# A change to a kernel

A Trainium2 kernel in raw Bass. Each change is traced through the code before it is run; then its result is given, and at the end why.

## The inputs

From the reference program:

~~~python
D_MODEL = 1024
BATCH = 1
SEQ = 256
DEPTH = 2
N_HEADS = 16
HEAD_DIM = D_MODEL // N_HEADS
D_FF = 4 * D_MODEL
N_A_LAYERS = DEPTH // 2
N_B_LAYERS = DEPTH - N_A_LAYERS
MOBA_BLOCK = 256
MOBA_TOPK = 3
MOBA_Q_CHUNK = 16
FOX_Q_BLOCK = 128
RMS_EPS = 1e-6
NEG_INF = -1e30
DEPTH_2 = 1
EXPAND = 2
D_MIX = EXPAND * D_MODEL
D_SSD = D_MIX // 2
D_MLA = D_MIX - D_SSD
SSD_HEAD_DIM = 64
SSD_HEADS = D_SSD // SSD_HEAD_DIM
SSD_GROUPS = 2
SSD_HPG = SSD_HEADS // SSD_GROUPS
SSD_STATE = 128
CONV_WIDTH = 4
CHUNK = 128
MLA_HEADS = 8
QK_NOPE = 64
QK_ROPE = 32
QK_DIM = QK_NOPE + QK_ROPE
V_HEAD = D_MLA // MLA_HEADS
Q_LORA = 384
KV_LORA = 256
ROPE_THETA = 10000.0
Q_BLOCK = 128
D_FF_2 = 2816
N_MOD = 9
EPS = 1e-6
D_CONV = D_SSD + 2 * SSD_GROUPS * SSD_STATE
IN_WIDTHS = (D_SSD, D_SSD, SSD_GROUPS * SSD_STATE, SSD_GROUPS * SSD_STATE,
             SSD_HEADS, Q_LORA, KV_LORA, QK_ROPE)
D_IN_PROJ = sum(IN_WIDTHS)
IN_SPLITS = tuple(int(v) for v in np.cumsum(IN_WIDTHS)[:-1])
def setup_inputs(seed=0):
    out = dict(first_inputs(seed))
    for name, value in second_inputs(seed + 1).items():
        if name != "x":
            out[name + "_2"] = value
    return out
def setup_inputs(seed=0):
    import zlib
    import numpy as np
    out = dict(_drawn_inputs(seed))
    spreads = {}
    factors = {'attn_norm': 8.0,
     'kv_norm': 8.0,
     'mlp_norm': 3.275,
     'final_norm': 2.708,
     'conv_b_2': 7.442,
     'd_skip_2': 7.442,
     'ssd_norm_w_2': 3.302,
     'q_norm_w_2': 8.0,
     'kv_norm_w_2': 3.142,
     'mla_norm_w_2': 3.257,
     'norm_ffn2_2': 3.438}
    for name, (base, spread) in spreads.items():
        noise = np.random.default_rng([zlib.crc32(name.encode()), seed]).standard_normal(out[name].shape)
        drawn = base * np.exp(spread * noise) if base else spread * noise
        out[name] = __import__('jax').numpy.asarray(drawn.astype(out[name].dtype))
    for name, factor in factors.items():
        out[name] = (out[name] * factor).astype(out[name].dtype)
    return out
~~~

## The kernel

This version passes the check below. Parts that the changes do not touch are left out, as marked.

~~~python
import itertools
from contextlib import ExitStack
import numpy as np
import concourse.bass as bass
from concourse import mybir
ALU = mybir.AluOpType
ACT = mybir.ActivationFunctionType
AX_X = mybir.AxisListType.X
F32 = mybir.dt.float32
F32R = mybir.dt.float32r
I32 = mybir.dt.int32
U32 = mybir.dt.uint32
P = 128
S = 256
TT = S // P
D = 1024
CT = D // P
H = 16
DH = D // H
F1 = 4096
F2 = 2816
HM = 8
# ... lines 23 to 25 left out
VH = 128
# ... lines 27 to 32 left out
TAILW = 16 + QL + KVL + ROPE
DT0, CQ0, CKV0, KR0 = 0, 16, 16 + QL, 16 + QL + KVL
UNIT = 2048
AW = UNIT // CT
RING = 3
# ... lines 38 to 44 left out
N_MLP = 2 * F1 // AW
# ... lines 46 to 48 left out
U_FFN1 = U_MLP1 + N_MLP
N_FFN = 3 * F2 // AW
U_TAIL = U_FFN1 + N_FFN
# ... lines 52 to 54 left out
U_Z = U_TAIL + 14
U_OUT = U_Z + 4
U_FFN2 = U_OUT + 8
U_END = U_FFN2 + N_FFN
CH1 = F1 // AW
CH2 = F2 // AW
CHUNK0 = {"mlp0": 0, "mlp1": CH1, "ffn1": 2 * CH1, "ffn2": 2 * CH1 + CH2}
MLP_BODY = 3
FFN_BODY = 2
X_BANK = [4, 5, 6, 4, 5, 4]
STAGES = ["attn0", "o0", "mlp0", "kv", "q", "o1", "mlp1", "ffn1", "mix", "lat", "mla", "ssd", "ffn2"]
PAIRS = {s: 3 if s == "lat" else 4 for s in STAGES}
PAIR0 = {s: sum(PAIRS[r] for r in STAGES[:i]) for i, s in enumerate(STAGES)}
TR_STAGES = [s for s in STAGES if s not in ("q", "o0", "o1")]
TR0 = {s: sum(PAIRS[r] for r in TR_STAGES[:i]) for i, s in enumerate(TR_STAGES)}
# ... lines 70 to 75 stand in the diff
PART = {"ffn1": 0, "mix": 1, "ffn2": 2, "out": 3}
ROWS_A = [("attn_norm", 16), ("mlp_norm", 16), ("kv_norm", 8), ("norm_ffn1_2", 8), ("norm_mix_2", 8),
          ("norm_ffn2_2", 8), ("ssd_norm_w_2", 8), ("mla_norm_w_2", 8), ("q_norm_w_2", 3), ("kv_norm_w_2", 2),
          ("c_2", 8), ("conv_b_2", 12)]
ROWS_B = [("b_ada_2", 72), ("conv_w_2", 48)]
COL_A = {n: sum(k for _, k in ROWS_A[:i]) for i, (n, _) in enumerate(ROWS_A)}
# ... lines 82 to 88 left out
def build(nc, t_in, out):
    g = t_in
    with ExitStack() as ctx:
        def sb(name, shape, dt=F32):
            return ctx.enter_context(nc.sbuf_tensor(name, shape, dt))
        def sem(name):
            return ctx.enter_context(nc.semaphore(name))
        raw = sb("raw", [P, RING, UNIT])
        whi = sb("whi", [P, RING, UNIT], F32R)
        wlo = sb("wlo", [P, RING, UNIT], F32R)
        x = sb("x", [P, TT, D])
        xn = sb("xn", [P, TT, D])
        ah = sb("ah", [P, CT, S], F32R)
        al = sb("al", [P, CT, S], F32R)
# ... lines 103 to 138 left out
        ps = ctx.enter_context(nc.psum_tensor("ps", [P, 8, 512], F32))
# ... lines 140 to 168 left out
        tmp2 = wflat[:, 1024:2048].rearrange("p (b n) -> p b n", b=2)
# ... lines 170 to 179 left out
        w_landed = [sem(f"w_landed{r}") for r in range(RING)]
        w_hi = sem("w_hi")
        w_lo = sem("w_lo")
        w_used = sem("w_used")
# ... lines 184 to 201 left out
        x_part = sem("x_part")
# ... lines 203 to 209 left out
        xn_act = sem("xn_act")
        xn_dve = sem("xn_dve")
# ... lines 212 to 218 stand in the diff
        qk_copied = sem("qk_copied")
        tok_copied = sem("tok_copied")
# ... lines 221 to 236 left out
        h_sq = sem("h_sq")
# ... lines 238 to 319 left out
        def slot(n):
            return n % RING
        def w_view(buf, s, kn, n):
            return buf[:, s, 0:kn * n].rearrange("p (c n) -> p c n", c=kn)
        def bank(b, n=512):
# ... lines 325 to 353 left out
        def load_rows(eng, tbl, names, row0):
            for name, k in names:
                v = g[name]
                src = {1: lambda: v.rearrange("(r n) -> r n", n=P),
# ... lines 358 to 360 left out
                eng.dma_start(rows[row0[name]:row0[name] + k, tbl, :], src).then_inc(landed_, 16)
        block = ctx.enter_context(nc.Block())
        @block.sync
        def _(sp):
            for t in range(TT):
                sp.dma_start(x[:, t], g["x"][0, t * P:(t + 1) * P, :]).then_inc(x_landed[t], 16)
            def load(n, s, src, land=None):
                kn, w = src.shape[1], src.shape[2]
                if not isinstance(n, int) or n >= RING:
                    sp.wait_ge(w_lo, n - RING + 1)
                sp.dma_start(w_view(raw, s, kn, w), src).then_inc(w_landed[s], 16)
# ... lines 372 to 411 left out
            def attention(n0, wq, wk, k0, wv, v0):
                for m, u in enumerate(QK_POS):
# ... lines 414 to 416 left out
                    if n0 + u == 0:
                        sp.dma_start(w_view(raw, 0, CT, AW)[:, 0:4], w[:, 0:4, col:col + AW]).then_inc(first_landed, 16)
                        sp.dma_start(w_view(raw, 0, CT, AW)[:, 4:8], w[:, 4:8, col:col + AW]).then_inc(w_landed[0], 16)
# ... lines 420 to 462 left out
            def link(ins):
                n[0] += 1
                ins.then_inc(pstep, 1)
                pool.wait_ge(pstep, n[0])
# ... lines 467 to 507 left out
        def _(act):
            A = nc.scalar
            done = [0]
            def split(n, s, size=UNIT):
                act.wait_ge(w_landed[s], landed(n, s))
                if not isinstance(n, int) or n >= RING:
                    act.wait_ge(w_used, used(n))
                A.activation(whi[:, s, 0:size], raw[:, s, 0:size], ACT.Copy).then_inc(w_hi, 1)
            def landed(n, s):
                if isinstance(n, int):
                    return 16 * (n // RING + 1)
                b, i = n
                return i * 32 + 16 * (b // RING + 1)
            def used(n):
                if isinstance(n, int):
                    return n - RING + 1
                b, i = n
                return i * 6 + (b - RING + 1)
            def splits(upto):
# ... lines 527 to 532 stand in the diff
                        act.wait_ge(x_landed[t], 16)
                    else:
                        act.wait_ge(x_ready, 2 * (j - 1) + t + 1)
                    A.activation(xn[:, t], x[:, t], ACT.Square, accum_out=sums[:, t:t + 1]).then_inc(sq_done, 1)
            def gained(stage_name, dst, gain, shift=None, npairs=4, bank_of=TBANK, ntiles=CT, first=0):
                for j in range(first, npairs):
                    act.wait_ge(tr_done, TR0[stage_name] + j + 1)
                    if stage_name == "q":
                        act.wait_ge(in_ready, PAIR0["kv"] + j + 1)
                    n = min(2, ntiles - 2 * j)
                    for q in range(n):
                        c = 2 * j + q
                        n0 = P if stage_name == "mix" and j == 0 else 0
# ... lines 546 to 556 stand in the diff
                A.activation(xn[:, 1], x[:, 1], ACT.Copy, scale=newt[:, 2, 1:2]).then_inc(xn1_done, 1)
            def gate_copy(k, factor):
                act.wait_ge(gate_ps, k + 1)
                A.activation(gB[:], banks(0, D), ACT.Copy, scale=factor).then_inc(gate_done, 1)
            def part_squares(b, t):
                for v in range(2):
                    cols = slice(512 * v, 512 * v + 512)
                    act.wait_ge(x_part, 4 * b + 2 * t + v + 1)
                    ins = A.activation(fscr[:, 2 * t + v] if b == 0 else xn[:, t, cols], x[:, t, cols], ACT.Square, scale=D ** -0.5,
# ... lines 566 to 576 left out
            def half_gained(gain, shift):
                act.wait_ge(half_tr, 1)
                for c in range(2):
                    ins = A.activation(tmp2[:, 0, c * S:c * S + P], ps[:, TBANK[0], c * S:c * S + P], ACT.Identity,
                                       scale=gain(c), bias=shift(c))
                ins.then_inc(half_hi, 1)
            def part_square(b, t, v):
                cols = slice(512 * v, 512 * v + 512)
                act.wait_ge(x_part, 4 * b + 2 * t + v + 1)
                return A.activation(xn[:, t, cols], x[:, t, cols], ACT.Square, scale=D ** -0.5,
                                    accum_out=sums[:, 2 * t + v:2 * t + v + 1])
            def part_norm(b, ahead=None):
                root_table()
                for t in range(TT):
# ... lines 591 to 600 left out
                    A.activation(xn[:, t, cols], (xn if b == 0 else x)[:, t, cols], ACT.Copy,
                                 scale=newt[:, 2, t:t + 1]).then_inc(xn_act, 1)
            def plain(h0, j, dst):
                act.wait_ge(pv_done, h0 + 4 * (j + 1))
                A.activation(dst.rearrange("p c n -> p (c n)"), bank(4 + j % 2), ACT.Copy).then_inc(in_hi, 1)
# ... lines 606 to 614 left out
            def p_copy(hg, h):
# ... lines 616 to 618 left out
                A.activation(pt[:, h % 2], bank(2 + h % 2, SEG), ACT.Copy).then_inc(p_copied, 1)
            def w_copy(hg, h):
# ... lines 621 to 623 left out
                A.activation(pt4[:, h % 4], bank(2 + h % 2, SEG), ACT.Copy).then_inc(p_copied, 1)
# ... lines 625 to 630 left out
            def conv_tap0(u):
                act.wait_ge(w_used, U_X[u] + 1)
                if u >= 2:
                    act.wait_ge(conv_out, u - 1)
                for q in range(2):
                    c = 2 * u + q
                    ins = A.activation(conv_buf(u)[:, q], ps[:, X_BANK[u], q * S:(q + 1) * S], ACT.Identity,
                                       scale=conv_w(3, c), bias=vA[:, COL_A["conv_b_2"] + c:COL_A["conv_b_2"] + c + 1])
# ... lines 639 to 643 left out
            def kv_copy(half):
                act.wait_ge(w_used, U_KV[half] + 1)
                src = banks(0, 768).rearrange("p (h n) -> p h n", h=4)
                A.activation(ktok[:, 0].rearrange("p (h n) -> p h n", h=HM)[:, 4 * half:4 * half + 4, 0:NOPE],
                             src[:, :, 0:NOPE], ACT.Copy)
                A.activation(vm[:, 0].rearrange("p (h n) -> p h n", h=HM)[:, 4 * half:4 * half + 4],
                             src[:, :, NOPE:192], ACT.Copy).then_inc(mq_tok, 1)
# ... lines 651 to 667 left out
            def tok_copy(idx, b0, dst):
                act.wait_ge(w_used, TOK_END[idx])
                act.wait_ge(r_ready, idx + 1)
                A.activation(dst, banks(b0, dst.shape[1]), ACT.Copy, scale=newt[:, 2, 0:1]).then_inc(tok_copied, 1)
            def chunk(cs, used_units, b, silu, buf):
                cs1 = cs + 1
                act.wait_ge(w_used, used_units)
                if not isinstance(cs, int) or cs > 0:
                    act.wait_ge(h_sq, cs)
                    act.wait_ge(h_hi, cs)
                if silu:
                    A.activation(hr, bank(b), ACT.Silu).then_inc(gated, 1)
                    act.wait_ge(h_sq, cs1)
                    A.activation(hh[:, buf].rearrange("p c n -> p (c n)"), hs, ACT.Copy).then_inc(h_hi, 1)
# ... lines 682 to 697 left out
            def swiglu(n0, c0):
                def body(i):
                    for j in range(FFN_BODY):
# ... lines 701 to 703 left out
                        used = n0 + 3 * (FFN_BODY * i + j) + 1 if isinstance(i, int) and i else up_end(n0, i, j, 3, FFN_BODY)
# ... lines 705 to 729 left out
            A.activation(whi[:, 0, 0:1024], raw[:, 0, 0:1024], ACT.Copy).then_inc(first_hi, 1)
            gained("attn0", ah, col(vA, COL_A, "attn_norm"), first=2)
            act.wait_ge(w_landed[0], 16)
            A.activation(whi[:, 0, 1024:UNIT], raw[:, 0, 1024:UNIT], ACT.Copy).then_inc(w_hi, 1)
# ... lines 734 to 749 left out
            A.activation(wfh[:], wf[:], ACT.Copy).then_inc(wf_hi, 1)
# ... lines 751 to 766 left out
            gained("mlp1", ah, col(vA, COL_A, "mlp_norm", CT), bank_of=O_BANK)
            square(3)
            mlp(U_MLP1, CHUNK0["mlp1"])
            splits(U_FFN1)
            part_norm(PART["ffn1"])
# ... lines 772 to 778 stand in the diff
            part_norm(PART["mix"], mod(1))
            gained("mix", ah, *mod(1))
            splits(U_TAIL + 5)
            act.wait_ge(w_used, TOK_END[2])
            A.activation(tail[:, 0], banks(0, TAILW), ACT.Copy).then_inc(tail_act, 1)
            act.wait_ge(tail_act, 1)
            act.wait_ge(tail_dve, 1)
            for t in range(TT):
                A.activation(xn[:, t, 0:QL], tail[:, t, CQ0:CQ0 + QL], ACT.Square, accum_out=sums[:, t:t + 1])
                ins = A.activation(xn[:, t, QL:QL + KVL], tail[:, t, CKV0:CKV0 + KVL], ACT.Square,
# ... lines 789 to 807 left out
            act.wait_ge(w_used, U_UQ + 2)
            A.activation(qtok[:, 0], banks(0, 768), ACT.Copy).then_inc(mq_tok, 1)
# ... lines 810 to 825 left out
            A.activation(xs[:, 0], banks(0, D), ACT.Copy).then_inc(xs_tok, 1)
            conv_silu(5)
            splits(U_Z + 3)
            act.wait_ge(w_used, U_Z + 2)
# ... lines 830 to 845 left out
            A.activation(rowc[0:H], rowf[0:H], ACT.Copy).then_inc(crow_hi, 1)
            act.wait_ge(r_ready, 3)
            A.activation(xn[:, 1], xn[:, 1], ACT.Copy, scale=newt[:, 2, 1:2]).then_inc(mla_act, 1)
            act.wait_ge(ac_done, 1)
            for h in range(H):
# ... lines 851 to 856 left out
                if 1 <= h <= 4:
                    gained("mla", bh, col(vA, COL_A, "mla_norm_w_2"), first=h - 1, npairs=h, bank_of=MLA_BANK)
# ... lines 859 to 861 left out
            for t in range(TT):
                act.wait_ge(y_ready, t + 1)
                for gr in range(2):
                    ins = A.activation(xn[:, t, 512 * gr:512 * gr + 512], xs[:, t, 512 * gr:512 * gr + 512],
                                       ACT.Square, accum_out=sums[:, 2 * t + gr:2 * t + gr + 1])
                ins.then_inc(ssd_sq, 1)
            splits(U_OUT + 4)
            gained("ssd", ah, col(vA, COL_A, "ssd_norm_w_2"))
# ... lines 870 to 876 stand in the diff
            for t in range(TT):
                part_squares(PART["out"], t)
                root(PART["out"], t)
            act.wait_ge(r_part, 2 * PART["out"] + 2)
            act.wait_ge(pre_out, 1)
            A.activation(x[:, 1, 0:512], hr, ACT.Copy, scale=newt[:, 2, 1:2]).then_inc(out_act, 1)
# ... lines 883 to 885 left out
        def _(dve):
            V = nc.vector
            n = [0]
            done = [0]
            def link(ins):
                n[0] += 1
                ins.then_inc(dstep, 1)
                dve.wait_ge(dstep, n[0])
            def split(u, s, size=UNIT):
                if isinstance(u, int):
                    dve.wait_ge(w_hi, u + 1)
                else:
                    dve.wait_ge(w_hi, u[1] * 6 + (u[0] + 1))
                V.tensor_tensor(wlo[:, s, 0:size], raw[:, s, 0:size], whi[:, s, 0:size].bitcast(F32),
                                ALU.subtract).then_inc(w_lo, 1)
            def splits(upto):
# ... lines 902 to 907 stand in the diff
                link(V.tensor_scalar(m, sums[:, 0:cols], 1.0 / width, EPS, ALU.mult, ALU.add))
                link(V.tensor_scalar(guess.bitcast(U32), m.bitcast(U32), 1, None, ALU.logical_shift_right))
                link(V.tensor_scalar(y.bitcast(I32), guess.bitcast(I32), -1.0, float(0x5F3759DF), ALU.mult, ALU.add))
                for step in range(3):
# ... lines 912 to 914 left out
                    if step < 2 or ready is None:
                        link(ins)
                if ready is not None:
# ... lines 918 to 930 left out
            def norm(j):
                dve.wait_ge(sq_done, 2 * j + 2)
                r = rstd(2, D, r_ready)
                V.tensor_scalar(xn[:, 0], x[:, 0], r[:, 0:1], None, ALU.mult).then_inc(xn_done, 1)
            def flat(a):
# ... lines 936 to 941 stand in the diff
                    elif shift is None:
                        for q in range(min(2, ntiles - 2 * j)):
                            c = 2 * j + q
                            src = ps[:, bank_of[j], q * S:(q + 1) * S]
                            ins = V.scalar_tensor_tensor(lo[:, c], src, gain(c), hi[:, c].bitcast(F32),
                                                         ALU.mult, ALU.subtract)
                    else:
                        link(V.tensor_copy(flat(hi[:, 2 * j:2 * j + 2]), tmp2[:, j % 2]))
# ... lines 950 to 955 stand in the diff
                link(V.tensor_copy(ah[:, 0:2, tt], v))
                return V.tensor_tensor(al[:, 0:2, tt], v, ah[:, 0:2, tt].bitcast(F32), ALU.subtract)
            def plain(stage_name, j, hi, lo):
                dve.wait_ge(in_hi, PAIR0[stage_name] + j + 1)
                V.tensor_tensor(flat(lo), bank(4 + j % 2), flat(hi).bitcast(F32), ALU.subtract).then_inc(in_ready, 1)
            def qk_copy(n0, m):
                dve.wait_ge(w_used, n0 + QK_POS[m] + 1)
# ... lines 963 to 967 left out
            def tok_copy(idx, b0, dst):
                dve.wait_ge(w_used, TOK_END[idx])
                V.tensor_scalar(dst, banks(b0 + 2, dst.shape[1]), newt[:, 2, 1:2], None, ALU.mult).then_inc(tok_copied2, 1)
            def head_max(hg, h, src, scale):
# ... lines 972 to 976 left out
                V.tensor_scalar(nmx[:, b], mx[:, b], -scale, None, ALU.mult).then_inc(maxed, 1)
            def o_part(h0, lo, hi):
                dve.wait_ge(exped, h0 + hi)
                link(V.reciprocal(rinv[:, :, lo:hi], rs[:, :, lo:hi]))
                dve.wait_ge(pv_done, h0 + hi)
                half, n = lo // (HM // 2), (hi - lo) * VH
                src = lambda t: ps[:, 7, t * VH:t * VH + VH] if hi == HM else ps[:, 6 - 2 * half + t, 0:n]
# ... lines 984 to 988 left out
            def block_heads(n0, h0, att, stage_name):
                scale = DH ** -0.5
# ... lines 991 to 1044 left out
            def residual_wait(idx, t):
                if t == 0:
                    dve.wait_ge(half_done, HALF0[idx] + 1)
                else:
                    dve.wait_ge(w_used, RES_END[idx])
            def part_wait(idx, t, v):
                if t == TT - 1 and v == 1:
                    dve.wait_ge(w_used, RES_END[idx])
                else:
                    dve.wait_ge(half_done, HALF0[idx] + 2 * t + v + 1)
            def residual(idx):
                for t in range(TT):
                    for v, done_ in ((0, x_half), (1, x_ready)):
                        if t == 0:
                            dve.wait_ge(half_done, HALF0[idx] + v + 1)
                        else:
                            dve.wait_ge(w_used, RES_END[idx] - 1 + v)
# ... lines 1062 to 1085 left out
            def part_rstd(b, t):
                m, y, r, half = newt[:, 0, t:t + 1], newt[:, 3, t:t + 1], newt[:, 2, t:t + 1], newt[:, 4, t:t + 1]
# ... lines 1088 to 1105 left out
            def part_scale(b):
                V.tensor_scalar(xn[:, 1, 0:512], (xn if b == 0 else x)[:, 1, 0:512], newt[:, 2, 1:2], None,
                                ALU.mult).then_inc(xn_dve, 1)
            def gained_parts(idx, k):
                dve.wait_ge(nb_landed, 16)
                for t in range(TT):
                    for v in range(2):
                        cols = slice(v * 512, v * 512 + 512)
                        part_wait(idx, t, v)
                        V.scalar_tensor_tensor(x[:, t, cols], bank(2 * t + v), rsq[:, k, t:t + 1], x[:, t, cols],
                                               ALU.mult, ALU.add).then_inc(x_part, 1)
                        dve.wait_ge(x_part, 2 * t + v + 1)
                        V.tensor_tensor(xn[:, t, cols], x[:, t, cols], nB[:, cols], ALU.mult).then_inc(xg_part, 1)
# ... lines 1119 to 1168 left out
            def chunk(cs, b, silu, buf):
# ... lines 1170 to 1172 left out
                if silu:
                    V.tensor_tensor(hs, hr, bank(b + 1), ALU.mult).then_inc(h_sq, 1)
                else:
                    V.tensor_tensor(hs, hr, hr, ALU.mult).then_inc(h_sq, 1)
                dve.wait_ge(h_sq, cs + 1)
                dve.wait_ge(h_hi, cs + 1)
                V.tensor_tensor(flat(hl[:, buf]), hs, flat(hh[:, buf]).bitcast(F32), ALU.subtract).then_inc(h_ready, 1)
# ... lines 1180 to 1254 left out
            def rows_lo(k):
                dve.wait_ge(crow_hi, k)
                V.tensor_tensor(rowc[32:32 + H], rowf[0:H], rowc[0:H].bitcast(F32), ALU.subtract).then_inc(crow_done, 1)
# ... lines 1258 to 1267 left out
            V.tensor_tensor(wlo[:, 0, 0:1024], raw[:, 0, 0:1024], whi[:, 0, 0:1024].bitcast(F32),
                            ALU.subtract).then_inc(first_lo, 1)
            gained("attn0", ah, al, gcol("attn_norm"), first=2)
            dve.wait_ge(w_hi, 1)
            V.tensor_tensor(wlo[:, 0, 1024:UNIT], raw[:, 0, 1024:UNIT], whi[:, 0, 1024:UNIT].bitcast(F32),
                            ALU.subtract).then_inc(w_lo, 1)
# ... lines 1274 to 1289 left out
            V.tensor_tensor(wfl[:], wf[:], wfh[:].bitcast(F32), ALU.subtract).then_inc(wf_done, 1)
# ... lines 1291 to 1314 left out
            V.scalar_tensor_tensor(sm[:, 5], sm[:, 0], 0.0, sm[:, 4], ALU.min, ALU.subtract).then_inc(lf_done, 1)
# ... lines 1316 to 1324 left out
            gained("mlp1", ah, al, gcol("mlp_norm", CT), bank_of=O_BANK)
            splits(U_MLP1 + 1)
            norm_sq(3, 1)
            mlp(U_MLP1, CHUNK0["mlp1"], ADA0, ADA1)
            for k, normw in enumerate(("norm_ffn1_2", "norm_mix_2", "norm_ffn2_2")):
                modulation(k, normw)
            gate_diag(0)
            splits(U_FFN1)
            gained_parts(3, 1)
# ... lines 1334 to 1340 stand in the diff
            gated_parts(4, PART["mix"])
            splits(U_TAIL + 1)
            gained("mix", ah, al, *mod(1))
            splits(U_TAIL + 5)
            dve.wait_ge(w_used, TOK_END[2])
# ... lines 1346 to 1368 left out
            dve.wait_ge(w_used, U_UQ + 2)
# ... lines 1370 to 1388 left out
            def kv_copy(half):
                dve.wait_ge(w_used, U_KV[half] + 1)
                src = banks(2, 768).rearrange("p (h n) -> p h n", h=4)
                V.tensor_copy(kt4[:, 1, 4 * half:4 * half + 4, 0:NOPE], src[:, :, 0:NOPE])
                V.tensor_copy(vm[:, 1].rearrange("p (h n) -> p h n", h=HM)[:, 4 * half:4 * half + 4],
                              src[:, :, NOPE:192]).then_inc(mq_tok2, 1)
# ... lines 1395 to 1456 left out
            V.tensor_scalar(xn[:, 0], xn[:, 0], r[:, 0:1], None, ALU.mult).then_inc(mla_done, 1)
# ... lines 1458 to 1462 left out
            dve.wait_ge(w_used, U_Z + 4)
# ... lines 1464 to 1488 left out
            for t in range(TT):
                for gr in range(2):
                    half = xs[:, t, 512 * gr:512 * gr + 512]
                    ins = V.tensor_scalar(half, half, r[:, 2 * t + gr:2 * t + gr + 1], None, ALU.mult)
                ins.then_inc(y_ready, 1)
            splits(U_OUT + 4)
            gained("ssd", ah, al, gcol("ssd_norm_w_2"))
            gate_diag(2)
# ... lines 1497 to 1503 stand in the diff
            for t in range(TT):
                gated_part(6, PART["out"], t)
                if t == 1:
                    dve.wait_ge(x_part, 4 * PART["out"] + 3)
                    V.tensor_tensor(hr, x[:, 1, 0:512], nB[:, 0:512], ALU.mult).then_inc(pre_out, 1)
                part_rstd(PART["out"], t)
# ... lines 1510 to 1514 left out
        def _(pe):
            T = nc.tensor
            def unit_wait(n):
                if isinstance(n, int):
                    pe.wait_ge(w_lo, n + 1)
                else:
                    pe.wait_ge(w_lo, n[1] * 6 + (n[0] + 1))
            def a_unit(n, s, b, xh, xl, stage_name=None):
                if stage_name == "attn0":
                    pe.wait_ge(first_lo, 1)
                else:
                    unit_wait(n)
                wh, wl = w_view(whi, s, CT, AW), w_view(wlo, s, CT, AW)
                for m in range(AW // P):
                    o = ps[:, b, m * S:(m + 1) * S]
                    for c in range(CT):
                        if stage_name == "attn0" and m == 0 and c == 4:
                            unit_wait(n)
                        if stage_name and m == 0 and c % 2 == 0:
                            pe.wait_ge(in_ready, PAIR0[stage_name] + c // 2 + 1)
                        wmh, wml = wh[:, c, m * P:(m + 1) * P], wl[:, c, m * P:(m + 1) * P]
# ... lines 1536 to 1541 stand in the diff
                wh, wl = w_view(whi, s, CT, AW), w_view(wlo, s, CT, AW)
                o = ps[:, b, m * S:(m + 1) * S]
                for c in range(CT):
                    wmh, wml = wh[:, c, m * P:(m + 1) * P], wl[:, c, m * P:(m + 1) * P]
                    T.matmul(o, wmh, xh[:, c], start=(c == 0), stop=False)
                    T.matmul(o, wmh, xl[:, c], start=False, stop=False)
                    ins = T.matmul(o, wml, xh[:, c], start=False, stop=(c == CT - 1))
                if m == AW // P - 1:
                    ins.then_inc(w_used, 1)
            def last_d_unit(n, s, xh, xl, c0):
                unit_wait(n)
                wh, wl = w_view(whi, s, 2, D), w_view(wlo, s, 2, D)
                for t in range(TT):
# ... lines 1555 to 1560 left out
                    ins.then_inc(half_done if t == 0 else w_used, 1)
            def last_pair(first, last, ready):
                units = (first, last)
                def part(u, t, v, k, row):
                    n, s, xh, xl, c0 = units[u]
# ... lines 1566 to 1569 left out
                for u in range(2):
                    pe.wait_ge(*ready[u])
                    unit_wait(units[u][0])
# ... lines 1573 to 1580 left out
                for v in range(2):
                    for u in range(2):
                        for k, row in rows_:
                            ins = part(u, 1, v, k, row)
                        if v == 1:
                            ins.then_inc(w_used, 1)
                        elif u == 1:
                            ins.then_inc(half_done, 1)
            def d_unit(n, s, b0, kn, width, xh, xl, c0, first, last, stage_name=None, per_t=2):
                unit_wait(n)
                wh, wl = w_view(whi, s, kn, width), w_view(wlo, s, kn, width)
                for k in range(kn):
                    c = c0 + k
                    if stage_name and c % 2 == 0:
                        pe.wait_ge(in_ready, PAIR0[stage_name] + c // 2 + 1)
# ... lines 1596 to 1605 left out
                ins.then_inc(w_used, 1)
# ... lines 1607 to 1610 left out
            def transposes(src, ready, bank_of=TBANK, ntiles=CT, before=None):
                for t in range(TT):
                    if isinstance(ready[t], tuple):
                        pe.wait_ge(*ready[t])
                    for c in range(ntiles):
                        if isinstance(ready[t], dict) and c in ready[t]:
                            pe.wait_ge(*ready[t][c])
                        if t == 0 and before and c in before:
                            pe.wait_ge(*before[c])
                        o = ps[:, bank_of[c // 2], (c % 2) * S + t * P:(c % 2) * S + (t + 1) * P]
                        ins = T.transpose(o, src[:, t, c * P:(c + 1) * P], ident[:])
                        if t == TT - 1 and (c % 2 == 1 or c == ntiles - 1):
                            ins.then_inc(tr_done, 1)
            def raw_T(j, before=None, bank_of=TBANK):
                transposes(x, [{0: (x_half, TT * (j - 1) + t + 1), 4: (x_ready, 2 * (j - 1) + t + 1)}
                               for t in range(TT)], bank_of, before=before)
            def r_rows(k):
                pe.wait_ge(rdiag_done, k + 1)
                T.matmul(ps[:, 3, S:2 * S], cum[:, P:S], rdiag.rearrange("p t n -> p (t n)"), start=True,
                         stop=True).then_inc(rrow_ps, 1)
            def part_T(b):
                pe.wait_ge(xn_act, 2 * b + 1)
                for _ in range(3):
                    for c in range(CT):
                        T.transpose(ps[:, TBANK[c // 2], (c % 2) * S:(c % 2) * S + P], xn[:, 0, c * P:(c + 1) * P],
                                    ident[:])
                transposes(xn, [(xn_act, 2 * b + 1), {0: (xn_dve, b + 1), 4: (xn_act, 2 * b + 2)}])
            def mla_heads(h0):
                def weights_T(h):
                    pe.wait_ge(exped, h0 + h + 1)
                    if h >= 2:
                        pe.wait_ge(p_copied, h0 + h - 1)
                    for k in range(3):
                        ins = T.transpose(ps[:, 2 + h % 2, k * P:(k + 1) * P], pb[:, h % 2, k * P:(k + 1) * P], ident[:])
                    ins.then_inc(p_tr, 1)
                def values(h):
                    pe.wait_ge(p_copied, h0 + h + 1)
                    half, hc = divmod(h, HM // 2)
# ... lines 1649 to 1669 left out
            def wo_part(n, t, v, c, first, last):
                wh, wl = w_view(whi, slot(n), 4, 512), w_view(wlo, slot(n), 4, 512)
                tt = slice(t * P, (t + 1) * P)
                xh, xl = (hh[:, c // 2, c % 2, tt], hl[:, c // 2, c % 2, tt]) if c < 6 else (ah[:, c, tt], al[:, c, tt])
# ... lines 1674 to 1677 left out
            def block_heads(n0, h0, att, stage_name, qh, ql):
# ... lines 1679 to 1693 left out
                def values(h):
                    pe.wait_ge(p_copied, h0 + h + 2)
                    if h >= 8 and h % 4 == 0:
                        pe.wait_ge(in_ready, PAIR0[stage_name] + h // 4 - 1)
                    c = (h % 4) // 2
                    pair = []
# ... lines 1700 to 1706 left out
                def fill(h):
# ... lines 1708 to 1714 left out
                    xh, xl = (qh, ql) if m % 2 else (ah, al)
# ... lines 1716 to 1719 left out
                for h in range(H):
# ... lines 1721 to 1724 left out
                    else:
                        if h + 2 < H:
                            score(h + 2)
                        for c, t in FIRST_WO[h - WOVEN]:
                            if c == 0 and t == 0:
                                unit_wait(n0 + 12)
                            if c % 2 == 0 and t == 0:
                                pe.wait_ge(in_ready, PAIR0[stage_name] + c // 2 + 1)
                            ins = wo_part(n0 + 12, t, 0, c, c == 0, False)
                        if h == H - 1:
                            ins.then_inc(w_used, 1)
# ... lines 1736 to 1766 left out
            def wo_units(n0, stage_name):
                unit_wait(n0 + 1)
# ... lines 1769 to 1771 left out
                ins.then_inc(w_used, 1)
                for t in range(TT):
                    for v in range(2):
                        if t == 0:
                            unit_wait(n0 + 2 + v)
                        for c in range(4, 8):
                            if t == 0 and v == 0 and c % 2 == 0:
                                pe.wait_ge(in_ready, PAIR0[stage_name] + c // 2 + 1)
                            ins = wo_part(n0 + 2 + v, t, v, c, False, c == 7)
                        ins.then_inc(half_done if t == 0 else w_used, 1)
            def mlp(n0, c0, stage_name, b0, nb):
                def up_(n, s, cs, b, name=None):
                    if not isinstance(cs, int) or cs - c0 >= MLP_BODY:
                        pe.wait_ge(gated, cs - (MLP_BODY - 1))
                    a_unit(n, s, b, ah, al, name)
                def body(i, ada=True):
                    st_ = isinstance(i, int)
                    for j in range(MLP_BODY):
                        u = n0 + 1 + 2 * j + (2 * MLP_BODY * i if st_ else 0)
                        up_(u if st_ else (u, i), slot(u), i * MLP_BODY + (c0 + j + 1), 4 + (j + 1) % MLP_BODY)
                        if j == 0 and ada and not (st_ and i == 0):
                            ada_sum(i + (b0 - 1))
                        if n0 == U_MLP1 and st_ and i * MLP_BODY + j == CH1 - 2:
                            last_pair((u + 1, slot(u + 1), hh[:, j], hl[:, j], 0),
                                      (u + 2, slot(u + 2), hh[:, 0], hl[:, 0], 0),
                                      [(h_ready, c0 + CH1 - 1), (h_ready, c0 + CH1)])
                            return
# ... lines 1799 to 1805 stand in the diff
                for i in range(nb, (CH1 - 1) // MLP_BODY):
                    body(i, i == nb)
                if nb == (CH1 - 1) // MLP_BODY:
# ... lines 1809 to 1811 left out
                pe.wait_ge(h_ready, c0 + CH1)
                last_d_unit(n0 + N_MLP - 1, slot(n0 + N_MLP - 1), hh[:, 0], hl[:, 0], 0)
            def swiglu(n0, c0, stage_name, gates):
                def pair(u, i, cs, b, name=None):
                    if not isinstance(cs, int) or cs - c0 >= FFN_BODY:
                        pe.wait_ge(h_sq, cs - (FFN_BODY - 1))
                    a_unit(u if i is None else (u, i), slot(u), b, ah, al, name)
                    a_unit(u + 1 if i is None else (u + 1, i), slot(u + 1), b + 1, ah, al)
                last = (CH2 - 1) // FFN_BODY - 1
                def body(i):
                    st_ = isinstance(i, int)
                    for j in range(FFN_BODY):
                        u = n0 + 2 + 3 * j + (3 * FFN_BODY * i if st_ else 0)
                        pair(u, None if st_ else i, i * FFN_BODY + (c0 + j + 1), 4 + 2 * ((j + 1) % FFN_BODY))
                        if st_ and i == last and j == FFN_BODY - 1:
                            last_pair((u + 2, slot(u + 2), hh[:, j], hl[:, j], 0),
                                      (u + 3, slot(u + 3), hh[:, 0], hl[:, 0], 0),
                                      [(h_ready, c0 + CH2 - 1), (h_ready, c0 + CH2)])
                            return
# ... lines 1831 to 1837 stand in the diff
                    body(i)
                body(last)
            pe.wait_ge(ident_done, 1)
# ... lines 1841 to 1866 left out
            for c in range(CT):
                if c % 2 == 0:
                    pe.wait_ge(in_ready, PAIR0["kv"] + c // 2 + 1)
# ... lines 1870 to 1881 left out
            a_unit(U_ATT1 + 2, slot(U_ATT1 + 2), QK_BANK[2], ah, al)
            for u in range(3):
# ... lines 1884 to 1888 left out
                d_unit(U_ATT1 + U_V + u, slot(U_ATT1 + U_V + u), 4, 2, D, ah, al, 2 * u, u == 0, False)
            pe.wait_ge(krow_landed, 16)
            block_heads(U_ATT1, H, 1, "o1", bh, bl)
            wo_units(U_WO1, "o1")
            raw_T(3, bank_of=O_BANK)
            mlp(U_MLP1, CHUNK0["mlp1"], "mlp1", ADA0, ADA1)
            pe.wait_ge(x_part, 4 * PART["ffn1"] + 2)
            gate_rows(0, (0, 1))
            part_T(PART["ffn1"])
            swiglu(U_FFN1, CHUNK0["ffn1"], "ffn1", 1)
            def tail_half(t):
                tt = slice(t * P, (t + 1) * P)
                wh, wl = w_view(whi, slot(U_TAIL), 2, TAILW), w_view(wlo, slot(U_TAIL), 2, TAILW)
                outs = [(ps[:, 2 * t + v // 512, 0:min(512, TAILW - v)], v, min(v + 512, TAILW))
                        for v in range(0, TAILW, 512)]
                for k in range(2):
                    for x_, w_ in ((ah, wh), (ah, wl), (al, wh)):
                        for o, v, e in outs:
                            ins = T.matmul(o, x_[:, k, tt], w_[:, k, v:e], start=(k == 0 and x_ is ah and w_ is wh),
# ... lines 1908 to 1919 left out
            pe.wait_ge(xn_act, 2 * mix + 1)
# ... lines 1921 to 1923 left out
            unit_wait(U_TAIL)
# ... lines 1925 to 1927 left out
            pe.wait_ge(in_ready, PAIR0["mix"] + 1)
            tail_half(1).then_inc(w_used, 1)
# ... lines 1930 to 1940 left out
            def z_part(u, t, o, first, last):
                n, c0 = U_Z + u, 4 * (u % 2)
                wh, wl = w_view(whi, slot(n), 4, 512), w_view(wlo, slot(n), 4, 512)
# ... lines 1944 to 1961 left out
            pe.wait_ge(in_ready, PAIR0["lat"] + 3)
# ... lines 1963 to 1991 left out
            unit_wait(U_Z + 2)
            z_part(2, 0, bank(4), True, False)
            z_part(2, 1, bank(5), True, True).then_inc(w_used, 1)
# ... lines 1995 to 1997 left out
            unit_wait(U_Z + 3)
# ... lines 1999 to 2014 left out
            z_part(3, 1, bank(4), True, True).then_inc(w_used, 1)
# ... lines 2016 to 2032 left out
            for h in range(H):
# ... lines 2034 to 2036 left out
                half, hc = divmod(h, 8)
                if h == 0:
                    pe.wait_ge(gate_done, 2)
                elif hc == 0:
                    pe.wait_ge(in_ready, PAIR0["mla"] + 2)
                cols = slice(hc * DH, (hc + 1) * DH)
                m_, v = pb[:, h % 2], [xdt[:, t, h * DH:(h + 1) * DH] for t in range(TT)]
                T.matmul(ps[:, Y_BANK[half][0], cols], m_[:, 0:P], v[0], start=True, stop=True)
                T.matmul(ps[:, Y_BANK[half][1], cols], m_[:, P:S], v[0], start=True, stop=False)
                T.matmul(ps[:, Y_BANK[half][1], cols], m_[:, S:SEG], v[1], start=False, stop=True).then_inc(y_done, 1)
            pe.wait_ge(in_ready, PAIR0["mla"] + 4)
            for u in range(3):
                d_unit(U_OUT + u, slot(U_OUT + u), 0, 2, D, bh, bl, 2 * u, u == 0, False)
            transposes(xs, [(y_ready, TT + t + 1) for t in range(TT)])
            d_unit(U_OUT + 3, slot(U_OUT + 3), 0, 2, D, bh, bl, 6, False, False)
            for u in range(4, 6):
                d_unit(U_OUT + u, slot(U_OUT + u), 0, 2, D, ah, al, 2 * u - 8, False, False, "ssd")
            last_pair((U_OUT + 6, slot(U_OUT + 6), ah, al, 4), (U_OUT + 7, slot(U_OUT + 7), ah, al, 6),
                      [(in_ready, PAIR0["ssd"] + 3), (in_ready, PAIR0["ssd"] + 4)])
            pe.wait_ge(x_part, 4 * PART["ffn2"] + 2)
            gate_rows(2, (0, 1))
            part_T(PART["ffn2"])
            swiglu(U_FFN2, CHUNK0["ffn2"], "ffn2", 3)
_INS = ["x", "attn_norm", "moba_w_qkv", "fox_w_q", "w_o", "kv_norm", "w_kv", "w_f", "b_f", "mlp_norm", "w_up",
        "w_down", "final_norm", "c_2", "positions_2", "w_ada_2", "b_ada_2", "norm_ffn1_2", "ffn1_w_gate_2",
        "ffn1_w_up_2", "ffn1_w_down_2", "norm_mix_2", "w_in_2", "conv_w_2", "conv_b_2", "dt_bias_2", "a_log_2",
# ... lines 2063 to 2081 left out
~~~

## The check

Each version is built for the chip and then run in the instruction-level simulator with its race detector on. The run must end, and the outputs must be finite and agree with the reference within bounds. A version can fail by a data race, a semaphore race, a deadlock, NaN or inf, wrong values, a read of memory that it has not written, or a refusal by the build. The simulator fills memory that was never written with NaN and refuses most reads of bytes that still belong to an earlier tile. The race detector takes semaphore waits and drains, with what follows from them, as order. Queue order serves between TensorE's matmuls and transposes, except in the row-tile case below; on another engine it does not order a compute instruction's write after an earlier compute instruction's read, whatever the distance. It also counts as data races, when nothing orders them, two engines on one PSUM bank and 32-partition quadrant, reads included; two matmuls from different row tiles of one tiling mode into one bank and quadrant; and two Pool instructions in which different Q7 cores both read or both write the same 16 partitions, the cores being counted from each operand's start partition. A wait on an engine's compute instruction covers its earlier compute instructions. Most reads of SBUF or PSUM bytes last written under another tensor's name are refused, padding included.

## Change 1, to the kernel above

~~~diff
--- before.py
+++ after.py
@@ -70,6 +70,7 @@
 TR0["q"] = TR0["kv"]
 NORMS = ["attn0", "mlp0", "kv", "mlp1", "final", "ffn1", "mix", "ffn2", "out"]
 TBANK = [4, 6, 5, 7]
+TILE = {"mlp0": 0, "mlp1": 1, "ffn1": 2, "ffn2": 3}
 MLA_BANK = [4, 7, 2, 3]
 O_PARTS = [(0, 4), (4, 7), (7, 8)]
 Y_BANK = [[5, 6], [4, 7]]
@@ -212,7 +213,11 @@
         xn_done = sem("xn_done")
         tr_done = sem("tr_done")
         in_hi = sem("in_hi")
+        tile_hi = sem("tile_hi")
+        tile_ready = sem("tile_ready")
         in_ready = sem("in_ready")
+        up_hi = sem("up_hi")
+        up_lo = sem("up_lo")
         dstep = sem("dstep")
         astep = sem("astep")
         pstep = sem("pstep")
@@ -527,6 +532,13 @@
                 while done[0] <= upto:
                     split(done[0], slot(done[0]), unit_size(done[0]))
                     done[0] += 1
+            def up_split(n):
+                s, half = slot(n), UNIT // 2
+                act.wait_ge(w_landed[s], landed(n, s))
+                act.wait_ge(w_used, used(n))
+                A.activation(whi[:, s, 0:half], raw[:, s, 0:half], ACT.Copy).then_inc(up_hi, 1)
+                A.activation(whi[:, s, half:UNIT], raw[:, s, half:UNIT], ACT.Copy).then_inc(w_hi, 1)
+                done[0] += 1
             def square(j):
                 for t in range(TT):
                     if j == 0:
@@ -546,11 +558,15 @@
                         src = ps[:, bank_of[j], q * S + n0:(q + 1) * S]
                         if shift is None:
                             ins = A.activation(dst[:, c], src, ACT.Copy, scale=gain(c))
+                            if c == 0 and stage_name in TILE:
+                                ins.then_inc(tile_hi, 1)
                         else:
                             if j >= 2 and q == 0:
                                 act.wait_ge(in_ready, PAIR0[stage_name] + j - 1)
                             ins = A.activation(tmp2[:, j % 2, q * S + n0:(q + 1) * S], src, ACT.Identity, scale=gain(c),
                                                bias=shift(c))
+                            if c == 0 and stage_name in TILE:
+                                ins.then_inc(tile_hi, 1)
                     ins.then_inc(in_hi, 1)
             def scale_rows(idx):
                 act.wait_ge(r_ready, idx + 1)
@@ -772,7 +788,7 @@
             act.wait_ge(mod_done, 3)
             mod = lambda k: (lambda c: mgain[:, k, c:c + 1], lambda c: modT[:, k, c:c + 1])
             gained("ffn1", ah, *mod(0))
-            splits(U_FFN1 + 1)
+            up_split(U_FFN1 + 1)
             gate_copy(0, 0.5)
             swiglu(U_FFN1, CHUNK0["ffn1"])
             splits(U_TAIL)
@@ -870,7 +886,7 @@
             splits(U_FFN2)
             part_norm(PART["ffn2"])
             gained("ffn2", ah, *mod(2))
-            splits(U_FFN2 + 1)
+            up_split(U_FFN2 + 1)
             gate_copy(2, 0.5)
             swiglu(U_FFN2, CHUNK0["ffn2"])
             root_table()
@@ -902,6 +918,15 @@
                 while done[0] <= upto:
                     split(done[0], slot(done[0]), unit_size(done[0]))
                     done[0] += 1
+            def up_split(u, k):
+                s, half = slot(u), UNIT // 2
+                dve.wait_ge(up_hi, k)
+                V.tensor_tensor(wlo[:, s, 0:half], raw[:, s, 0:half], whi[:, s, 0:half].bitcast(F32),
+                                ALU.subtract).then_inc(up_lo, 1)
+                dve.wait_ge(w_hi, u + 1)
+                V.tensor_tensor(wlo[:, s, half:UNIT], raw[:, s, half:UNIT], whi[:, s, half:UNIT].bitcast(F32),
+                                ALU.subtract).then_inc(w_lo, 1)
+                done[0] += 1
             norms = [0]
             def rstd(cols, width, ready=None):
                 m, guess, y, p = (newt[:, k, 0:cols] for k in range(4))
@@ -936,6 +961,12 @@
                 return a.rearrange("p c n -> p (c n)")
             def gained(stage_name, hi, lo, gain, shift=None, npairs=4, bank_of=TBANK, ntiles=CT, first=0):
                 for j in range(first, npairs):
+                    if stage_name in TILE and j == 0:
+                        dve.wait_ge(tile_hi, TILE[stage_name] + 1)
+                        first_tile(hi, lo, gain(0), shift is not None, bank_of, 0).then_inc(tile_ready, 1)
+                        dve.wait_ge(in_hi, PAIR0[stage_name] + 1)
+                        first_tile(hi, lo, gain(1), shift is not None, bank_of, 1).then_inc(in_ready, 1)
+                        continue
                     dve.wait_ge(in_hi, PAIR0[stage_name] + j + 1)
                     if stage_name == "mix" and j == 0:
                         ins = half_split(1)
@@ -950,6 +981,13 @@
                         ins = V.tensor_tensor(flat(lo[:, 2 * j:2 * j + 2]), tmp2[:, j % 2],
                                               flat(hi[:, 2 * j:2 * j + 2]).bitcast(F32), ALU.subtract)
                     ins.then_inc(in_ready, 1)
+            def first_tile(hi, lo, scale, shifted, bank_of, c):
+                if shifted:
+                    src = tmp2[:, 0, c * S:(c + 1) * S]
+                    link(V.tensor_copy(hi[:, c], src))
+                    return V.tensor_tensor(lo[:, c], src, hi[:, c].bitcast(F32), ALU.subtract)
+                return V.scalar_tensor_tensor(lo[:, c], ps[:, bank_of[0], c * S:(c + 1) * S], scale,
+                                              hi[:, c].bitcast(F32), ALU.mult, ALU.subtract)
             def half_split(t):
                 tt = slice(t * P, t * P + P)
                 v = tmp2[:, 0].rearrange("p (c n) -> p c n", c=2)[:, :, tt]
@@ -1334,7 +1372,7 @@
             def mod(k):
                 return lambda c: mgain[:, k, c:c + 1], lambda c: modT[:, k, c:c + 1]
             gained("ffn1", ah, al, *mod(0))
-            splits(U_FFN1 + 1)
+            up_split(U_FFN1 + 1, 1)
             swiglu(U_FFN1, CHUNK0["ffn1"])
             splits(U_TAIL)
             dve.wait_ge(gate_done, 1)
@@ -1497,7 +1535,7 @@
             splits(U_FFN2)
             gated_parts(5, PART["ffn2"])
             gained("ffn2", ah, al, *mod(2))
-            splits(U_FFN2 + 1)
+            up_split(U_FFN2 + 1, 2)
             swiglu(U_FFN2, CHUNK0["ffn2"])
             dve.wait_ge(gate_done, 3)
             dve.wait_ge(nb_landed, 32)
@@ -1536,6 +1574,37 @@
                         T.matmul(o, wmh, xh[:, c], start=(c == 0), stop=False)
                         T.matmul(o, wmh, xl[:, c], start=False, stop=False)
                         ins = T.matmul(o, wml, xh[:, c], start=False, stop=(c == CT - 1))
+                ins.then_inc(w_used, 1)
+            def entry_unit(n, s, b, xh, xl, stage_name, tile=None, within=None):
+                unit_wait(n)
+                wh, wl = w_view(whi, s, CT, AW), w_view(wlo, s, CT, AW)
+                for c in range(CT):
+                    if c == 0 and tile is not None:
+                        pe.wait_ge(tile_ready, tile + 1)
+                    elif c % 2 == 0 or (c == 1 and tile is not None):
+                        pe.wait_ge(in_ready, PAIR0[stage_name] + c // 2 + 1)
+                    for m in range(AW // P):
+                        if within and (c, m) == (1, 1):
+                            within()
+                        o = ps[:, b, m * S:(m + 1) * S]
+                        wmh, wml = wh[:, c, m * P:(m + 1) * P], wl[:, c, m * P:(m + 1) * P]
+                        T.matmul(o, wmh, xh[:, c], start=(c == 0 and m == 0), stop=False)
+                        T.matmul(o, wmh, xl[:, c], start=False, stop=False)
+                        ins = T.matmul(o, wml, xh[:, c], start=False, stop=(c == CT - 1))
+                ins.then_inc(w_used, 1)
+            def up_unit(n, s, b, k):
+                wh, wl = w_view(whi, s, CT, AW), w_view(wlo, s, CT, AW)
+                for c in range(CT):
+                    if c == 0:
+                        pe.wait_ge(up_lo, k)
+                    elif c == 4:
+                        unit_wait(n)
+                    for m in range(AW // P):
+                        o = ps[:, b, m * S:(m + 1) * S]
+                        wmh, wml = wh[:, c, m * P:(m + 1) * P], wl[:, c, m * P:(m + 1) * P]
+                        T.matmul(o, wmh, ah[:, c], start=(c == 0 and m == 0), stop=False)
+                        T.matmul(o, wmh, al[:, c], start=False, stop=False)
+                        ins = T.matmul(o, wml, ah[:, c], start=False, stop=(c == CT - 1))
                 ins.then_inc(w_used, 1)
             def half_unit(n, s, b, xh, xl, m, stage_name=None):
                 unit_wait(n)
@@ -1799,7 +1868,7 @@
                         pe.wait_ge(h_ready, i * MLP_BODY + (c0 + j + 1))
                         d_unit(u + 1 if st_ else (u + 1, i), slot(u + 1), 0, 2, D, hh[:, j], hl[:, j], 0,
                                st_ and i == 0 and j == 0, False)
-                up_(n0, slot(n0), c0, 4, stage_name)
+                entry_unit(n0, slot(n0), 4, ah, al, stage_name, TILE[stage_name])
                 body(0)
                 with pe.Fori(1, nb) as i:
                     body(i)
@@ -1831,7 +1900,9 @@
                         pe.wait_ge(h_ready, i * FFN_BODY + (c0 + j + 1))
                         d_unit(u + 2 if st_ else (u + 2, i), slot(u + 2), 0, 2, D, hh[:, j], hl[:, j], 0,
                                st_ and i == 0 and j == 0, False)
-                pair(n0, None, c0, 4, stage_name)
+                pe.wait_ge(h_sq, c0 - (FFN_BODY - 1))
+                entry_unit(n0, slot(n0), 4, ah, al, stage_name, TILE[stage_name])
+                up_unit(n0 + 1, slot(n0 + 1), 5, {"ffn1": 1, "ffn2": 2}[stage_name])
                 pe.wait_ge(gate_done, gates)
                 body(0)
                 with pe.Fori(1, last) as i:
~~~

### Trace

1. The diff, in order.
- Constants: `TILE` maps mlp0, mlp1, ffn1, ffn2 to 0..3.
- Semaphores: `tile_hi`, `tile_ready`, `up_hi`, `up_lo`.
- ACT `up_split(n)`: splits one weight unit in two halves of `whi`, raising `up_hi` then `w_hi`.
- ACT `gained`: at c == 0 of a TILE stage the activation also raises `tile_hi`, in both branches.
- ACT calls: `splits(U_FFN1 + 1)` and `splits(U_FFN2 + 1)` become `up_split`.
- DVE `up_split(u, k)`: `wlo` in halves, raising `up_lo` then `w_lo`.
- DVE `gained`: pair 0 of a TILE stage becomes two `first_tile` calls, raising `tile_ready` then `in_ready`.
- DVE `first_tile`: reads tmp2 or the PSUM transpose bank; its two calls become `up_split(…, 1)` and `up_split(…, 2)`.
- PE `entry_unit` and `up_unit`: c outside, m inside, one start per bank.
- PE `mlp`: first `up_` becomes `entry_unit` on bank 4.
- PE `swiglu`: first `pair` becomes an `h_sq` wait, `entry_unit` on bank 4 and `up_unit` on bank 5.

2. Can the new `h_sq` wait hang? `pe.wait_ge(h_sq, c0 - (FFN_BODY - 1))` is c0 - 1. AW = 2048/8 = 256, CH1 = 16 and CH2 = 11, so c0 = 32 for ffn1 and 43 for ffn2. The waits are for 31 and 42. DVE `chunk` raises `h_sq` once per chunk in both the silu and the square branch, so 32 chunks precede ffn1 and 43 precede ffn2. Both values are reached earlier, and the wait is met.

3. Do the counts of the split units hold? After `splits(U_FFN1)`, done is U_FFN1 + 1, so `up_split(U_FFN1 + 1)` handles exactly the unit the old call handled. It raises `w_hi` once and `w_lo` once, as one unit must, and done advances by one on both engines. ACT waits `w_used` at n - 2, as the old `split` did. `up_hi` and `up_lo` go to 1 in ffn1 and 2 in ffn2, matching k = 1 and 2.

4. Does `up_unit` read only split bytes? With kn = 8 and n = 256, c covers bytes of elements 256c to 256c + 255, so c = 0..3 is elements 0..1023, the first half. `up_lo` follows `up_hi`, so both whi and wlo halves are written. At c == 4 `unit_wait(n)` asks `w_lo` >= n + 1, raised after the second half. The SP reload of raw also waits on `w_lo`, whose increment covers the earlier DVE read. These orders close.

5. Does one start per bank lose the second half's first product? At c = 0, m = 0 the matmul has start=True into columns 0..255. The Trainium skill's page on PSUM says that it clears the written-bits of the whole 2 KiB bank over the written quadrants. At c = 0, m = 1, columns 256..511 have clear bits, so start=False overwrites and later ones add. m = 0 is never restarted. By the written-bits alone the sums come out right. No earlier open group in bank 4 is visible whose bits would be needed.

6. Do the tile semaphores match? `gained` in ACT raises `tile_hi` once per stage on c = 0 and `in_hi` on c = 1 for j = 0, different instructions. DVE waits `tile_hi` at TILE + 1 and raises `tile_ready` once. PE waits `tile_ready` at tile + 1. For ffn1 that is 3 at every point. `in_ready` is still raised once per pair, by the c = 1 call. Counts close.

7. What does PE now wait for before its first write to bank 4 in ffn1? The lines are `unit_wait(n)` and, for c == 0, `pe.wait_ge(tile_ready, tile + 1)`. The old `a_unit` waited `in_ready` at PAIR0["ffn1"] + 1 before its first matmul. That increment followed DVE's wait on `in_hi`, which ACT raises only on the c = 1 activation.

8. Who still reads bank 4 at that moment? `TBANK = [4, 6, 5, 7]`, and `part_T` calls `transposes(xn, …)` with the default, so tiles c = 0 and c = 1 lie in bank 4, columns 0..255 and 256..511. ACT `gained("ffn1", ah, *mod(0))` also uses the default: `src = ps[:, bank_of[j], q * S + n0:(q + 1) * S]`, that is bank 4, columns 0..255 for c = 0 and 256..511 for c = 1. `tile_hi` is raised by the c = 0 activation alone. DVE then runs `first_tile(…, 0)` from tmp2 and raises `tile_ready`. The activation for c = 1 has no increment that PE has seen.

9. Does another wait cover the c = 1 activation? The candidate is `unit_wait(U_FFN1)`. On ACT, `splits(U_FFN1)` comes before `part_norm` and `gained("ffn1")`; on DVE, `splits(U_FFN1)` comes before `gained_parts(3, 1)`. So `w_lo` for that unit is raised before the transposes are read, and it covers nothing. The `h_sq` wait concerns mlp1's chunks, also earlier. A wait on an engine's compute instruction covers its earlier compute instructions, and the c = 1 activation is later than the c = 0 one. Program order on ACT does not reach PE. The first wait that covers it is `in_ready` at c == 1 in `entry_unit`, after six matmuls into bank 4.

10. What do those six matmuls touch? For c = 0, m = 0: columns 0..255 of bank 4, with start=True. For c = 0, m = 1: columns 256..511, exactly the transposed tile that ACT's c = 1 activation reads. This is an unordered write after read on the same bytes. The m = 0 matmuls also meet that read in the same bank and all four quadrants; the PSUM page says that any two engines on one bank and quadrant collide, whatever the address.

11. Other entries: ffn2 has the same default banks and the same lines, so it repeats the case. In mlp1 the banks are O_BANK, whose values are left out; mlp0's call is left out too. There DVE's second `first_tile` also reads the transpose bank after `tile_ready`. If it is bank 4 the conflict comes earlier; the printed ffn1 lines suffice.

12. Weighing: the semaphore counts, weight halves and written-bits close. The open access is `entry_unit`'s first matmuls into bank 4 while ACT's c = 1 read of bank 4 is ordered only by a later `in_ready`. The missing order is independent of timing, so the race detector should report it. The forecast is a data race with a PSUM bank conflict.

Verdict before the run: it fails with a data race (chance of passing: 4 in 100).

### Result

The version failed with a data race.

~~~text
PsumBankConflict: PSUM bank conflict (core 0): DVE READ(ps) and the earlier Activation READ(ps) both use PSUM bank 4, partitions 0-31, and nothing orders them: the earlier instruction is Activation instruction #98 and engine DVE is only synchronized with Activation instructions through #97.
Prior Instruction I-928 : ACT Activation out=[dt.float32r@ah_set+256:[[2048, 128], [1, 256]]] in=[dt.float32@ps_set+2304:[[4096, 128], [1, 256]], 0, dt.float32@vA_set+17:[[105, 128], [1, 1]], 0] func=ActivationFunctionType.Copy  update:S[in_hi]++1
Current Instruction I-2401 : DVE TensorScalarPtr wait:S[tile_hi]>=1 out=[dt.float32r@al_set:[[2048, 128], [1, 256]]] in=[dt.float32@ps_set+2048:[[4096, 128], [1, 256]], dt.float32@vA_set+16:[[105, 128], [1, 1]], dt.float32@ah_set:[[2048, 128], [1, 256]]] op0=AluOpType.mult reverse0=False op1=AluOpType.subtract reverse1=False apply_transpose=False is_tensor_scalar_addr=False is_scalar_tensor_tensor=True is_tensor_tensor_scan=False negate_second_output=False  update:S[tile_ready]++1
~~~

## Why change 1 failed

Another version passed the same check. Against the failing version (the hunks that bear on the fault; 2 others are left out):

~~~diff
--- before.py
+++ after.py
@@ -70,7 +70,8 @@
 TR0["q"] = TR0["kv"]
 NORMS = ["attn0", "mlp0", "kv", "mlp1", "final", "ffn1", "mix", "ffn2", "out"]
 TBANK = [4, 6, 5, 7]
-TILE = {"mlp0": 0, "mlp1": 1, "ffn1": 2, "ffn2": 3}
+FFN_BANK = [2, 6, 5, 7]
+TILE = {"ffn1": 0, "ffn2": 1}
 MLA_BANK = [4, 7, 2, 3]
 O_PARTS = [(0, 4), (4, 7), (7, 8)]
 Y_BANK = [[5, 6], [4, 7]]
@@ -558,8 +559,6 @@
                         src = ps[:, bank_of[j], q * S + n0:(q + 1) * S]
                         if shift is None:
                             ins = A.activation(dst[:, c], src, ACT.Copy, scale=gain(c))
-                            if c == 0 and stage_name in TILE:
-                                ins.then_inc(tile_hi, 1)
                         else:
                             if j >= 2 and q == 0:
                                 act.wait_ge(in_ready, PAIR0[stage_name] + j - 1)
@@ -787,7 +786,7 @@
             part_norm(PART["ffn1"])
             act.wait_ge(mod_done, 3)
             mod = lambda k: (lambda c: mgain[:, k, c:c + 1], lambda c: modT[:, k, c:c + 1])
-            gained("ffn1", ah, *mod(0))
+            gained("ffn1", ah, *mod(0), bank_of=FFN_BANK)
             up_split(U_FFN1 + 1)
             gate_copy(0, 0.5)
             swiglu(U_FFN1, CHUNK0["ffn1"])
@@ -885,7 +884,7 @@
             gained("ssd", ah, col(vA, COL_A, "ssd_norm_w_2"))
             splits(U_FFN2)
             part_norm(PART["ffn2"])
-            gained("ffn2", ah, *mod(2))
+            gained("ffn2", ah, *mod(2), bank_of=FFN_BANK)
             up_split(U_FFN2 + 1)
             gate_copy(2, 0.5)
             swiglu(U_FFN2, CHUNK0["ffn2"])
@@ -963,9 +962,9 @@
                 for j in range(first, npairs):
                     if stage_name in TILE and j == 0:
                         dve.wait_ge(tile_hi, TILE[stage_name] + 1)
-                        first_tile(hi, lo, gain(0), shift is not None, bank_of, 0).then_inc(tile_ready, 1)
+                        first_tile(hi, lo, 0).then_inc(tile_ready, 1)
                         dve.wait_ge(in_hi, PAIR0[stage_name] + 1)
-                        first_tile(hi, lo, gain(1), shift is not None, bank_of, 1).then_inc(in_ready, 1)
+                        first_tile(hi, lo, 1).then_inc(in_ready, 1)
                         continue
                     dve.wait_ge(in_hi, PAIR0[stage_name] + j + 1)
                     if stage_name == "mix" and j == 0:
@@ -981,13 +980,10 @@
                         ins = V.tensor_tensor(flat(lo[:, 2 * j:2 * j + 2]), tmp2[:, j % 2],
                                               flat(hi[:, 2 * j:2 * j + 2]).bitcast(F32), ALU.subtract)
                     ins.then_inc(in_ready, 1)
-            def first_tile(hi, lo, scale, shifted, bank_of, c):
-                if shifted:
-                    src = tmp2[:, 0, c * S:(c + 1) * S]
-                    link(V.tensor_copy(hi[:, c], src))
-                    return V.tensor_tensor(lo[:, c], src, hi[:, c].bitcast(F32), ALU.subtract)
-                return V.scalar_tensor_tensor(lo[:, c], ps[:, bank_of[0], c * S:(c + 1) * S], scale,
-                                              hi[:, c].bitcast(F32), ALU.mult, ALU.subtract)
+            def first_tile(hi, lo, c):
+                src = tmp2[:, 0, c * S:(c + 1) * S]
+                link(V.tensor_copy(hi[:, c], src))
+                return V.tensor_tensor(lo[:, c], src, hi[:, c].bitcast(F32), ALU.subtract)
             def half_split(t):
                 tt = slice(t * P, t * P + P)
                 v = tmp2[:, 0].rearrange("p (c n) -> p c n", c=2)[:, :, tt]
@@ -1371,7 +1367,7 @@
             gained_parts(3, 1)
             def mod(k):
                 return lambda c: mgain[:, k, c:c + 1], lambda c: modT[:, k, c:c + 1]
-            gained("ffn1", ah, al, *mod(0))
+            gained("ffn1", ah, al, *mod(0), bank_of=FFN_BANK)
             up_split(U_FFN1 + 1, 1)
             swiglu(U_FFN1, CHUNK0["ffn1"])
             splits(U_TAIL)
@@ -1534,7 +1530,7 @@
             gate_diag(2)
             splits(U_FFN2)
             gated_parts(5, PART["ffn2"])
-            gained("ffn2", ah, al, *mod(2))
+            gained("ffn2", ah, al, *mod(2), bank_of=FFN_BANK)
             up_split(U_FFN2 + 1, 2)
             swiglu(U_FFN2, CHUNK0["ffn2"])
             dve.wait_ge(gate_done, 3)
@@ -1701,9 +1697,9 @@
                 pe.wait_ge(xn_act, 2 * b + 1)
                 for _ in range(3):
                     for c in range(CT):
-                        T.transpose(ps[:, TBANK[c // 2], (c % 2) * S:(c % 2) * S + P], xn[:, 0, c * P:(c + 1) * P],
+                        T.transpose(ps[:, FFN_BANK[c // 2], (c % 2) * S:(c % 2) * S + P], xn[:, 0, c * P:(c + 1) * P],
                                     ident[:])
-                transposes(xn, [(xn_act, 2 * b + 1), {0: (xn_dve, b + 1), 4: (xn_act, 2 * b + 2)}])
+                transposes(xn, [(xn_act, 2 * b + 1), {0: (xn_dve, b + 1), 4: (xn_act, 2 * b + 2)}], FFN_BANK)
             def mla_heads(h0):
                 def weights_T(h):
                     pe.wait_ge(exped, h0 + h + 1)
@@ -1868,7 +1864,7 @@
                         pe.wait_ge(h_ready, i * MLP_BODY + (c0 + j + 1))
                         d_unit(u + 1 if st_ else (u + 1, i), slot(u + 1), 0, 2, D, hh[:, j], hl[:, j], 0,
                                st_ and i == 0 and j == 0, False)
-                entry_unit(n0, slot(n0), 4, ah, al, stage_name, TILE[stage_name])
+                entry_unit(n0, slot(n0), 4, ah, al, stage_name)
                 body(0)
                 with pe.Fori(1, nb) as i:
                     body(i)
@@ -1963,7 +1959,7 @@
             wo_units(U_WO1, "o1")
             raw_T(3, bank_of=O_BANK)
             mlp(U_MLP1, CHUNK0["mlp1"], "mlp1", ADA0, ADA1)
-            pe.wait_ge(x_part, 4 * PART["ffn1"] + 2)
+            pe.wait_ge(x_part, 4 * PART["ffn1"] + 3)
             gate_rows(0, (0, 1))
             part_T(PART["ffn1"])
             swiglu(U_FFN1, CHUNK0["ffn1"], "ffn1", 1)
@@ -2124,7 +2120,7 @@
                 d_unit(U_OUT + u, slot(U_OUT + u), 0, 2, D, ah, al, 2 * u - 8, False, False, "ssd")
             last_pair((U_OUT + 6, slot(U_OUT + 6), ah, al, 4), (U_OUT + 7, slot(U_OUT + 7), ah, al, 6),
                       [(in_ready, PAIR0["ssd"] + 3), (in_ready, PAIR0["ssd"] + 4)])
-            pe.wait_ge(x_part, 4 * PART["ffn2"] + 2)
+            pe.wait_ge(x_part, 4 * PART["ffn2"] + 3)
             gate_rows(2, (0, 1))
             part_T(PART["ffn2"])
             swiglu(U_FFN2, CHUNK0["ffn2"], "ffn2", 3)
~~~

The message names mlp0: the scalar at `vA_set+16` is `mlp_norm` column 0, and `tile_hi` is awaited at 1. In the unshifted branch ACT's c = 0 activation raises `tile_hi`; its c = 1 activation, I-928, then reads `ps_set+2304`, bank 4, columns 256 to 511, and raises `in_hi`. DVE waits only `dve.wait_ge(tile_hi, TILE[stage_name] + 1)`, then `first_tile` reads `ps[:, bank_of[0], c * S:(c + 1) * S]`, bank 4 from column 0. DVE is therefore ordered through #97, and I-928 is #98. The columns are disjoint, but the check counts two engines on one bank and quadrant, reads included.

In the passing kernel `dve.wait_ge(in_hi, PAIR0[stage_name] + j + 1)` came before that read.

The repair cures it: mlp0 and mlp1 leave `TILE`, the unshifted `tile_hi` increment goes, and `first_tile` reads only `tmp2`, in SBUF. `mlp` calls `entry_unit` without a tile, so PE again waits `in_ready`.

The results on a chip can be harmed when the two reads overlap: the PSUM page of the Trainium skill measured ScalarE-read with VectorE-read on one bank and quadrant raising `PSUM_COLLISION` and returning wrong data. Not run on a chip here.

The trace in hindsight. Steps 7 to 10 decided the forecast with a real missing order, PE's bank 4 writes in ffn1 against ACT's c = 1 read, but not the pair the message names. The DVE read in the unshifted `first_tile` against the c = 1 activation was never tested; step 11 only touched the DVE's later read and left mlp0 open because its call is left out. That pair needed no bank value, since both sides use `bank_of[0]`.

The pair of steps 7 to 10 was not reached by this run. The passing version lacks it: `FFN_BANK` puts the first pair's transposes in bank 2 while `entry_unit` writes bank 4, and `x_part` is awaited at + 3, past DVE's read of bank 2.

To carry over. When a signal is moved to the first of two PSUM reads that share a bank, check every engine it releases against the second read, reads included, since PSUM is guarded by bank and quadrant and disjoint columns do not help.
